# A change to a kernel

A Trainium2 kernel in Tile. Each change is traced through the code before it is run; then its result is given, and at the end why.

## The inputs

From the reference program:

~~~python
D_MODEL = 1024
BATCH = 1
SEQ = 1024
DEPTH = 1
MEM_LEN = 256
GLA_HEADS = 4
GLA_DK = 64
GLA_DV = 128
GLA_RANK = 16
GLA_TAU = 16.0
GLA_CHUNK = 64
GLA_QK = GLA_HEADS * GLA_DK
GLA_V = GLA_HEADS * GLA_DV
FOX_HEADS = 4
FOX_HD = 128
FOX_W = FOX_HEADS * FOX_HD
FOX_BLOCK = 128
MEM_HEADS = 4
MEM_HD = 128
MEM_W = MEM_HEADS * MEM_HD
N_BRANCH = 3
BRANCH_W = 512
D_FF = -(-8 * D_MODEL // (3 * 256)) * 256
EPS = 1e-6
IN_SIZES = (GLA_QK, GLA_QK, GLA_V, GLA_V, GLA_RANK,
            FOX_W, FOX_W, FOX_W, FOX_HEADS,
            MEM_W,
            N_BRANCH * D_MODEL)
IN_WIDTH = sum(IN_SIZES)
IN_OFFSETS = tuple(int(o) for o in np.cumsum(IN_SIZES)[:-1])
kernel_name = "hybrid_gla_fox_mem_parallel_trunk"
_drawn_inputs = setup_inputs
def setup_inputs(seed: int = 0) -> dict:
    key = jax.random.key(seed)
    ks = jax.random.split(key, 24)
    L, D = DEPTH, D_MODEL
    def nrm(k, shape, scale):
        return jax.random.normal(k, shape, jnp.float32) * scale
    def gain(k, shape):
        return 1.0 + 0.02 * jax.random.normal(k, shape, jnp.float32)
    return {
        "x": nrm(ks[0], (BATCH, SEQ, D), 1.0),
        "mem": nrm(ks[1], (BATCH, MEM_LEN, D), 1.0),
        "g_mix": gain(ks[2], (L, D)),
        "w_in": nrm(ks[3], (L, D, IN_WIDTH), D ** -0.5),
        "w_gla_a2": nrm(ks[4], (L, GLA_RANK, GLA_QK), GLA_RANK ** -0.5),
        "b_gla_a": nrm(ks[5], (L, GLA_QK), 0.1),
        "g_gla_out": gain(ks[6], (L, GLA_V)),
        "b_fox_f": nrm(ks[7], (L, FOX_HEADS), 0.1),
        "g_fox_q": gain(ks[8], (L, FOX_HD)),
        "g_fox_k": gain(ks[9], (L, FOX_HD)),
        "g_mem": gain(ks[10], (L, D)),
        "w_mem_kv": nrm(ks[11], (L, D, 2 * MEM_W), D ** -0.5),
        "g_mem_q": gain(ks[12], (L, MEM_HD)),
        "g_mem_k": gain(ks[13], (L, MEM_HD)),
        "b_gate": nrm(ks[14], (L, N_BRANCH * D), 0.1),
        "w_branch": nrm(ks[15], (L, N_BRANCH, BRANCH_W, D), BRANCH_W ** -0.5),
        "w_out": nrm(ks[16], (L, D, D), D ** -0.5),
        "g_ffn": gain(ks[17], (L, D)),
        "w_ffn_gate": nrm(ks[18], (L, D, D_FF), D ** -0.5),
        "w_ffn_up": nrm(ks[19], (L, D, D_FF), D ** -0.5),
        "w_ffn_down": nrm(ks[20], (L, D_FF, D), D_FF ** -0.5),
    }
def setup_inputs(seed=0):
    import zlib
    import numpy as np
    out = dict(_drawn_inputs(seed))
    spreads = {}
    factors = {'g_mix': 3.068,
     'b_gla_a': 3.701,
     'g_gla_out': 8.0,
     'b_fox_f': 5.207,
     'g_fox_q': 8.0,
     'g_fox_k': 8.0,
     'g_mem': 8.0,
     'g_mem_q': 8.0,
     'g_mem_k': 8.0,
     'b_gate': 3.035,
     'g_ffn': 11.713}
    for name, (base, spread) in spreads.items():
        noise = np.random.default_rng([zlib.crc32(name.encode()), seed]).standard_normal(out[name].shape)
        drawn = base * np.exp(spread * noise) if base else spread * noise
        out[name] = __import__('jax').numpy.asarray(drawn.astype(out[name].dtype))
    for name, factor in factors.items():
        out[name] = (out[name] * factor).astype(out[name].dtype)
    return out
~~~

## The kernel

This version passes the check below. Parts that the changes do not touch are left out, as marked.

~~~python
from contextlib import ExitStack
import concourse.bass as bass
import concourse.tile as tile
from concourse import mybir
F32 = mybir.dt.float32
F32R = mybir.dt.float32r
AF = mybir.ActivationFunctionType
ALU = mybir.AluOpType
PSUM = bass.MemoryType.PSUM
DRAM = bass.MemoryType.DRAM
P = 128
S = 1024
D = 1024
KT = 8
M = 256
DFF = 2816
NF = DFF // P
EPS = 1e-6
H2 = (slice(0, 512), slice(512, 1024))
NP = NF // 2
# ... lines 21 to 27 left out
class Lanes:
    def __init__(self):
        self.t, self.lanes, self.n = 0.0, [], 0
    def add(self, gen, rank, filler=False):
        self.n += 1
        self.lanes.append([(filler, rank, self.n), gen, 0.0, None])
        self.lanes.sort(key=lambda x: x[0])
    def run(self, fillers=False):
        while any(fillers or not x[0][0] for x in self.lanes):
# ... lines 37 to 39 left out
            go = [x for x in self.lanes if x[3] is None]
# ... lines 41 to 55 left out
def trunk(tc, xT, memT, wT, wmkv, wmq0, wmq1, wgv, wfox, a2, par, cst, wbr, wout, wfg, wfu, wfd, outT):
    nc = tc.nc
    root = ExitStack()
# ... lines 59 to 61 left out
    cp = pool(root, "const")
# ... lines 63 to 67 left out
    ident = cs[:, 0:P]
    tri = cs[:, P:2 * P]
    after = cs[:, 3 * P:]
    ones = cp.tile([P, P], F32, name="ones")
    mhalf = cp.tile([P, 1], F32, name="mhalf")
    rc = cp.tile([P, KT], F32, name="rc")
    def rsqrt_(out, x, n, inv):
        nc.vector.tensor_scalar(out, x, inv, EPS, ALU.mult, ALU.add)
        nc.gpsimd.tensor_tensor(out, out, mhalf.broadcast_to([P, n]), ALU.pow)
    def row_factors(ssqs, bank, rcol, rb, dg):
        ps = bank()
# ... lines 79 to 87 left out
        for sl in H2:
# ... lines 89 to 101 left out
    hl = [hp_.tile([P, S], F32R, name=f"hl{k}") for k in range(KT)]
# ... lines 103 to 107 left out
    factors = []
# ... lines 109 to 111 left out
        raw = ts_.tile([P, S], F32, tag="raw", bufs=2, name="raw")
        hi = ts_.tile([P, S], F32R, tag="whi", bufs=2, name="whi")
        lo = ts_.tile([P, S], F32R, tag="wlo", bufs=2, name="wlo")
# ... lines 115 to 118 left out
    def t_mm(ps, hi, lo, k, sl, kw=None):
        kw = k if kw is None else kw
        ks = slice(kw * P, (kw + 1) * P)
# ... lines 122 to 144 left out
        raw = tm_.tile([P, 768], F32, tag="raw", bufs=2, name="raw")
        hi = tm_.tile([P, 768], F32R, tag="whi", bufs=5, name="whi")
        lo = tm_.tile([P, 768], F32R, tag="wlo", bufs=5, name="wlo")
# ... lines 148 to 151 left out
    def strip_lane(src, evac):
        w = [tm_load(src[:, sl], 512) for sl in H2]
        pst = [bank("pm", 2), bank("pm", 2)]
# ... lines 155 to 163 left out
        for h, sl in enumerate(H2):
            evac(h, sl, pst[h])
        yield 0, LAG["strip"]
    def mem_group(src, evac):
        pst = [bank("pm", 2), bank("pm", 2)]
# ... lines 169 to 181 left out
    def group_lane(src, n, nm, evac, gate=None):
# ... lines 183 to 196 left out
        nc.scalar.activation(hi, ps, AF.Copy, scale=g)
# ... lines 198 to 213 left out
    ssq = [sp.tile([P, S], F32, name="ssq"), ts_.tile([P, S], F32, tag="gz", bufs=1, name="ssq_b")]
# ... lines 215 to 218 left out
    def w0_load(pl, src, n, *tags):
        raw, hi, lo = (pl.tile([P, n], t, tag=tag, bufs=b, name="w0") for t, tag, b in tags)
        def part(a, b, c):
            nc.sync.dma_start(raw[:, a:b], src[:, c + a:c + b])
            nc.vector.tensor_copy(hi[:, a:b], raw[:, a:b])
            nc.vector.tensor_tensor(lo[:, a:b], raw[:, a:b], hi[:, a:b].bitcast(F32), ALU.subtract)
# ... lines 225 to 229 left out
    for k in range(KT):
        xr = sp.tile([P, S], F32, tag="xr", bufs=5, name="xr")
        g = pr[:, C_GMIX + k:C_GMIX + k + 1]
        for sl in H2 if k == 0 else (slice(0, S),):
# ... lines 234 to 247 left out
        sq = sp.tile([P, S], F32, tag="sq", bufs=2, name="sq") if k > 1 else ssq[k]
# ... lines 249 to 256 left out
    z0 = [sp.tile([P, S], F32, tag="sq", bufs=2, name="z0") for j in range(2)]
    for j in range(2):
        for h, sl in enumerate(H2):
# ... lines 260 to 263 left out
        yield from row_factors(ssq[:1], lambda: bank("at", 3), rc, rbc, sp.tile([P, S], F32, tag="xr", bufs=5, name="diag"))
# ... lines 265 to 273 left out
    def mem_lane():
        for q in range(2):
# ... lines 276 to 280 left out
            sq = sp.tile([P, 4, M], F32, tag="xr", bufs=5, name="msq")
# ... lines 282 to 285 left out
        ps = bank("at", 3)
# ... lines 287 to 289 left out
        ready = []
# ... lines 291 to 318 left out
    lanes.add(gate_lane(range(2, 24)), 9, filler=True)
# ... lines 320 to 358 left out
    def cross_lane(units):
        for h, u in units:
            yield lambda: qT[h, u // 2][2] if (h, u // 2) in qT else None
            qa, qb, _ = qT[h, u // 2]
# ... lines 363 to 404 left out
        yield from group_lane(wmq1, M, KT, mq_evac(1), gate=lambda m: 0 if crossed[0] >= (3 if m < 4 else 7) else None)
# ... lines 406 to 420 left out
    at = [gp.tile([P, 512], F32, name=f"at{i}") for i in range(2)]
# ... lines 422 to 433 left out
    def gla_pair(pair):
# ... lines 435 to 437 left out
        for sl in H2:
# ... lines 439 to 442 left out
        nc.scalar.activation(e, e, AF.Exp, scale=-1.0)
# ... lines 444 to 446 left out
        for sl in H2:
            nc.vector.tensor_tensor_scan(cum[:, sl], smask, z[:, sl], 0.0, ALU.mult, ALU.add)
        last = chunks(cum)[:, :, 63:64]
# ... lines 450 to 456 left out
        gate = [gp.tile([P, S], F32, tag="gate", bufs=2, name="gate") for h in range(2)]
# ... lines 458 to 467 left out
        nc.scalar.activation(eb, eb, AF.Exp, scale=1.0 / 16)
        nc.vector.tensor_tensor(ko, kk, eb, ALU.mult)
        ec = gp.tile([P, S], F32, tag="gt", bufs=3, name="ec")
        nc.scalar.activation(ec, cum, AF.Exp, scale=-1.0 / 16)
        nc.vector.tensor_tensor(kk, kk, ec, ALU.mult)
        ea = gp.tile([P, S], F32, tag="gt", bufs=3, name="ea")
        nc.scalar.activation(ea, cum, AF.Exp, scale=1.0 / 16)
# ... lines 475 to 498 left out
        for hf in range(2):
# ... lines 500 to 547 left out
            def out_norm(hf=hf, osb=osb, oss=oss):
# ... lines 549 to 552 left out
                for h in range(2):
                    yield lambda h=h: 0 if len(gated) > h else None
                    ps = bank("at", 3)
                    for t in range(4):
                        nc.tensor.transpose(ps[:, t * P:(t + 1) * P], osb[:, h, t, :], ident)
                    gsl = gate[h][:, H2[hf]]
                    hd = pair * 2 + h
                    nc.vector.scalar_tensor_tensor(gsl, ps, gs[:, hd:hd + 1], gsl, ALU.mult, ALU.mult)
                    nc.sync.dma_start(y_d[hd][:, H2[hf]], gsl)
                    yield 430, LAG["bank"]
                ends.append(lanes.t)
            lanes.add(out_norm(), 0)
        yield lambda: 0 if len(ends) == 2 else None
    def forget_lane():
        z, e = (gp.tile([P, KT, 4], F32, name=f"lf{i}") for i in range(2))
        nc.vector.tensor_tensor(z, gf[:, :, 16:20], pr[:, C_BF:C_BF + 4].unsqueeze(1).broadcast_to([P, KT, 4]), ALU.add)
        nc.scalar.activation(e, z, AF.Abs)
        nc.scalar.activation(e, e, AF.Exp, scale=-1.0)
# ... lines 571 to 574 left out
        nc.vector.scalar_tensor_tensor(z, z, 0.0, e, ALU.min, ALU.subtract)
        nc.vector.tensor_copy(lf, z.unsqueeze(1).broadcast_to([P, 4, KT, 4]))
# ... lines 577 to 581 left out
        ps = bank("at", 3)
        nc.tensor.matmul(ps[:, :P], after, fl(lf), start=True, stop=False)
        nc.tensor.matmul(ps[:, :P], ones, fl(later), start=False, stop=True)
        rs = gp.tile([P, 2 * P], F32, name="rs")
        nc.scalar.copy(rs[:, :P], ps[:, :P])
        yield 430, 1500
        ps = bank("at", 3)
        nc.tensor.transpose(ps[:, :P], rs[:, :P], ident)
        nc.scalar.copy(rs[:, P:], ps[:, :P])
# ... lines 591 to 595 left out
    G.close()
    F = ExitStack()
    fp = pool(F, "fox", side="right")
    identr = fp.tile([P, P], F32R, name="identr")
    negr = fp.tile([P, P], F32R, name="negr")
    nc.gpsimd.tensor_copy(identr, ident)
# ... lines 602 to 604 left out
    def fox_evac(h):
        now, out = {}, qkv[h]
        def evac(m, ps):
            t = m % 4
            if t == 0:
                now["raw"] = fp.tile([P, 4, M], F32, tag="qk", bufs=2, name="qk")
                now["ss"] = fp.tile([P, 8], F32, tag="ss", bufs=2, name="ss")
                out["v"].append((fp.tile([P, 4, P], F32R, tag="vh", bufs=3, name="vh"),
# ... lines 613 to 615 left out
            nc.scalar.activation(raw[:, t, :], ps[:, :M], AF.Copy, scale=r)
# ... lines 617 to 619 left out
            if t == 3:
                def queries_keys():
                    rsqrt_(ss, ss, 8, 1.0 / P)
                    rv = raw.rearrange("p t (h c) -> p (t h) c", c=P)
                    nc.vector.tensor_tensor(rv, rv, ss.unsqueeze(2).broadcast_to([P, 8, P]), ALU.mult)
                    yield 0, LAG["fox_q"]
                    for w, (nm, g, bufs) in enumerate((("q", gs[:, 4:5], 2), ("k", pr[:, C_FK:C_FK + 1], 3))):
                        ps2 = bank("at", 3)
                        for i in range(4):
                            nc.tensor.transpose(ps2[:, i * P:(i + 1) * P], raw[:, i, w * P:(w + 1) * P], ident)
# ... lines 630 to 632 left out
                        out[nm].append((a, b, lanes.t + LAG["split"]))
# ... lines 634 to 636 left out
    def fox_proj_lane():
        for h in range(4):
            def gate(m, h=h):
                if m % 4:
                    return 0
                return 0 if done[0] >= (4 * h - 2 if m == 0 else 4 * h) else None
            yield from group_lane(wfox[h], 384, KT, fox_evac(h), gate=gate)
    def fox_lane():
        tail = None
        for h in range(4):
            for j in range(4):
# ... lines 648 to 651 left out
                nc.sync.dma_start(R[:, :W].rearrange("p (t k) -> p t k", k=P), r_d[j:j + 1, :2 * j + 2, h, :].broadcast_to([P, 2 * j + 2, P]))
                nc.gpsimd.tensor_tensor(R[:, W - P:W], R[:, W - P:W], cs[:, 2 * P:3 * P], ALU.add)
                pp = []
                for t in range(2):
# ... lines 656 to 662 left out
                    for c in range(nch):
                        n = min(512, w - c * 512)
                        ka, kb = kvq["k"][c][:2]
                        ps = bank("at", 3)
# ... lines 667 to 671 left out
                        cc = slice(c * 512, c * 512 + n)
                        nc.vector.tensor_tensor_reduce(sc[:, cc], ps[:, :n], R[:, cc], 1.0,
                                                       -3.0e38 if c == 0 else mx[:, c - 1:c], ALU.add, ALU.max, mx[:, c:c + 1])
                        yield 3 * max(n, 256) / 2.4 + 54, 0
                    nc.vector.tensor_scalar(mx[:, 2:3], mx[:, nch - 1:nch], -1.0, None, ALU.mult)
                    nc.scalar.activation(sc[:, :w], sc[:, :w], AF.Exp, bias=mx[:, 2:3], accum_out=sm)
                    nc.vector.reciprocal(sm, sm)
                    nc.vector.tensor_scalar(sc[:, :w], sc[:, :w], sm, None, ALU.mult)
                    pp.append(sc)
# ... lines 681 to 686 left out
                for kp in range(j + 2):
                    if kp <= j:
                        pt = bank("at", 3)
                        n = 512 if kp < j else 384
                        for kb in range(2):
                            for t in range(2):
                                if kp == j and kb == 1 and t == 0:
                                    continue
                                c = kb * M + t * P if n == 512 or kb == 0 else M
                                ks = (2 * kp + kb) * P
                                nc.tensor.transpose(pt[:, c:c + P], pp[t][:, ks:ks + P], ident)
                        a = fp.tile([P, 512], F32R, tag="pa", bufs=2, name="pa")
                        b = fp.tile([P, 512], F32R, tag="pb", bufs=2, name="pb")
                        nc.scalar.copy(a[:, :n], pt[:, :n])
                        nc.vector.tensor_tensor(b[:, :n], pt[:, :n], a[:, :n].bitcast(F32), ALU.subtract)
                        def pv(h=h, j=j, kp=kp, n=n, a=a, b=b, o=o, v=kvq["v"]):
                            for kb in range(2):
                                va, vb = (x[:, (2 * kp + kb) % 4, :] for x in v[(2 * kp + kb) // 4])
                                sl = slice(kb * M, min(n, kb * M + M))
# ... lines 706 to 709 left out
                            if kp == j:
                                y = fp.tile([P, M], F32, tag="y", bufs=2, name="y")
                                nc.scalar.copy(y, o)
                                nc.sync.dma_start(y_d[4 + h][:, j * M:(j + 1) * M], y)
                        wait.append((pv, lanes.t + 428 + LAG["fox_pt"]))
# ... lines 715 to 730 left out
    F.close()
    TM.close()
    lanes.run(True)
    def load_split(pl, src, n, tag, rb, hb, lb=None):
        raw = pl.tile([P, n], F32, tag=tag + "r", bufs=rb, name="raw")
        nc.sync.dma_start(raw, src)
        hi = pl.tile([P, n], F32R, tag=tag + "h", bufs=hb, name="hi")
        lo = pl.tile([P, n], F32R, tag=tag + "l", bufs=lb or hb, name="lo")
        nc.scalar.copy(hi, raw)
        nc.vector.tensor_tensor(lo, raw, hi.bitcast(F32), ALU.subtract)
        return hi, lo
    def mm3(pst, hi, lo, xs, first, last, more=False):
        for ps, (a, _) in zip(pst, xs):
            nc.tensor.matmul(ps, hi, a, start=first, stop=False, skip_group_check=more)
        for ps, (_, b) in zip(pst, xs):
            nc.tensor.matmul(ps, hi, b, start=False, stop=False, skip_group_check=more)
        for ps, (a, _) in zip(pst, xs):
# ... lines 748 to 758 stand in the diff
        raw = yp.tile([P, S], F32, tag="yr", bufs=2, name="raw")
        nc.sync.dma_start(raw, src)
        y_n[0] += 1
        if y_n[0] % 5 == 0:
            return split(fifth(), fifth(), raw)
        return split(yp.tile([P, S], F32R, tag="yh", bufs=4, name="hi"), yp.tile([P, S], F32R, tag="yl", bufs=4, name="lo"),
                     raw)
    def split(hi, lo, raw):
        nc.scalar.copy(hi, raw)
        nc.vector.tensor_tensor(lo, raw, hi.bitcast(F32), ALU.subtract)
        return hi, lo
# ... lines 770 to 783 stand in the diff
            for jj in range(4):
# ... lines 785 to 791 stand in the diff
                    for k in range(4):
                        c = (j2 * 4 + k) * P
                        mm3(pst, hi[:, c:c + P], lo[:, c:c + P], [(ys[k][0][:, s], ys[k][1][:, s]) for s in H2],
# ... lines 795 to 879 stand in the diff
            if first:
                self.at = {"A11": (*first, 0), "A12": (*first, 512)}
        def load(self):
            self.ra, self.rb = w4(), w4()
            nc.sync.dma_start(self.ra, self.src[:, 0:S])
            nc.sync.dma_start(self.rb, self.src[:, S:2 * S])
        def a(self):
# ... lines 887 to 943 stand in the diff
        banks = {}
        for i, (bk, an, bn) in enumerate(SEQ):
            first = bk not in banks
            if first:
                banks[bk] = bank8()
            ps = banks[bk]
            for k in range(nk):
                (ah, al), (bh, bl) = A(an, k), B(bn, k)
                mm3([ps], ah, al, [(bh, bl)], first and k == 0, k == nk - 1, not first)
                if k == nk - 1:
                    reads[i](ps)
                yield
    hB = lambda name, k: hops[name, k]
    class Pair:
# ... lines 958 to 963 stand in the diff
                nc.scalar.copy(t[i][l], ps)
            return read
        def plus(self, t, i, l, then):
            def read(ps):
                add(t[i][l], ps, t[i][l])
                then(i, l)
            return read
        def reads(self, t, then, last):
            return [self.keep(t, 0, 0), self.plus(t, 0, 0, then), self.keep(t, 0, 1), self.keep(t, 1, 1),
# ... lines 973 to 991 stand in the diff
            sub(t4, b21, t2)
            for i, t in enumerate((b11, b21, t2, t1, t3, b22, t4)):
                nc.gpsimd.dma_start(act_d[p][i], t)
    class Sums:
        def __init__(self, p):
            self.p, ta, tb = p, w4(), w4()
            self.t = [t[:, s] for t in (ta, tb) for s in H2]
            for o in range(4):
                nc.sync.dma_start(self.t[o].rearrange("p (j c) -> p j c", c=P),
                                  wfd[:, p, :, o, :].rearrange("j p c -> p j c"))
        def make(self):
            a11, a12, a22, a21 = self.t
            add(a22, a21, a22)
            sub(a21, a11, a21)
            sub(a11, a22, a11)
            sub(a12, a12, a11)
            for o, t in enumerate((a11, a22, a21, a12)):
                nc.gpsimd.dma_start(sum_d[self.p][:, :, o, :].rearrange("j p c -> p j c"),
                                    t.rearrange("p (j c) -> p j c", c=P))
    ORDER = ("B11", "B21", "T2", "T1", "T3", "B22", "T4")
    acc = [[None, None] for j in range(KT)]
# ... lines 1013 to 1062 stand in the diff
            ops[x] = split(hi, lo, lo.bitcast(F32))
        del raw[:k]
# ... lines 1065 to 1155 stand in the diff
                              wfd[jj, p0:p0 + n, :, 0:2, :].rearrange("n p o c -> p n o c"))
            for w in range(2):
                for q in range(n):
                    nc.sync.dma_start(self.raws[1 + w][:, q, :].rearrange("p (o c) -> p o c", c=P),
                                      sum_d[p0 + q][jj, :, 2 * w:2 * w + 2, :])
            nc.sync.dma_start(self.raws[3], wfd[jj, p0:p0 + n, :, 2, :].rearrange("n p c -> p n c"))
# ... lines 1162 to 1168 stand in the diff
                    "A22": (3, 0)}[name]
            return tuple(t[:, k, o:o + P] for t in self.hl[w])
    steps = [(b, jj, sum(DOWN[:b]), n) for b, n in enumerate(DOWN) for jj in range(4)]
    share = lambda i, n: 7 * n * (i + 1) // 11 - 7 * n * i // 11
    da = tc.manual_schedule(engines={mybir.EngineType.DVE, mybir.EngineType.Activation})
    da.__enter__()
    pairs += [Pair() for p in range(2, NP)]
    strip = [g0, u0, g1] + [Strip(w[p]) for p in range(1, NP) for w in (wfg, wfu)][1:]
    strip[3].load()
    for n in range(2, 2 * NP):
        p, up = n // 2, n % 2
        end = n == 2 * NP - 1
        q = q2 if n == 2 else pairs[p].up(strip[n].get) if up else pairs[p].gate(strip[n].get)
        nxt = None if end else strip[n + 1]
        if end:
# ... lines 1184 to 1193 stand in the diff
                sums.make()
            if i == 0 and up and p == 4:
                sums = Sums(0)
            if i == 3 and up and p == 4:
                sums.make()
            if end:
                left(name, 4)
                if i in (2, 4, 5, 6):
                    wts.part()
                if i > 1:
                    part(share(i - 2, DOWN[0]))
            else:
                if i == 2:
                    nxt.a()
                if i == 4:
                    nxt.b()
                if i == 5:
                    nxt.c_sums()
                    nxt.d()
                if i == 6:
                    nxt.c()
# ... lines 1215 to 1220 stand in the diff
        wts = Weights(*steps[s_ + 1][1:]) if s_ + 1 < len(steps) else None
        j1, j2 = jj, jj + 4
        if b == 1:
            xs = {j: w4() for j in (j1, j2)}
            for j, x in xs.items():
                for h, sl in enumerate(H2):
                    nc.sync.dma_start(x[:, sl], x_d[j][h])
        if jj == 1 and not end:
            need(p0 + n, DOWN[b + 1])
        def into(j, h, done):
            def read(ps):
                if acc[j][h] is None:
                    acc[j][h] = cell("acc")
                    nc.scalar.copy(acc[j][h], ps)
                    return
                t = acc[j][h]
                add(t, ps, t)
                if done and end:
                    nc.sync.dma_start(outT[j][:, H2[h]], t)
            return read
        q = products(w.get, lambda name, k: ops[name, p0 + k], n,
                     [into(j1, 0, False), into(j1, 0, True), into(j1, 1, False), into(j2, 1, False),
                      into(j2, 1, True), into(j1, 1, True), into(j2, 0, True)])
        for i, (_, _, name) in enumerate(SEQ):
            go(q, n)
            if jj == 0 and i < 6:
                part(share(5 + i, n))
            if jj == 3 and not end:
                left(name, n)
            if s_ == 1 and i == 1:
                pairs[NP - 1].store(NP - 1)
            if b == 1 and i in (3, 5):
                j = j1 if i == 3 else j2
                for h, sl in enumerate(H2):
                    add(acc[j][h], acc[j][h], xs[j][:, sl])
            if wts and i in (2, 4, 5, 6):
                wts.part()
            if i > 1 and jj == 3 and not end:
                part(share(i - 2, DOWN[b + 1]))
        go(q)
    da.__exit__(None, None, None)
    pe.__exit__(None, None, None)
    root.close()
def kernel(**inputs):
# ... lines 1265 to 1268 left out
    cc = np.ascontiguousarray
    def strips(w):
        k, n = w.shape[0] // P, w.shape[1] // P
        return cc(w.reshape(k, P, n, P).transpose(2, 1, 0, 3)).reshape(n, P, k * P)
    def group(w):
        return cc(w.reshape(4, 2, P, w.shape[1]).transpose(0, 2, 1, 3)).reshape(4, P, 2 * w.shape[1])
    def pairs(w):
        n = w.shape[1] // 256
        return cc(w.reshape(2, 4, P, n, 2, P).transpose(3, 2, 4, 0, 1, 5)).reshape(n, P, 2 * S)
    cols = lambda v: cc(v.reshape(-1, P).T)
# ... lines 1279 to 1282 left out
    sl = lambda v, i, n=P: v[:, i * n:(i + 1) * n]
# ... lines 1284 to 1287 left out
    cst[:, 2 * P:3 * P] = np.where(idx[None, :] > idx[:, None], -1e30, 0.0)
# ... lines 1289 to 1293 left out
    ins = {
        "xT": cc(a["x"][0].T).reshape(KT, P, S),
        "memT": cc(a["mem"][0].T.reshape(2, 4, P, M).transpose(0, 2, 1, 3)),
        "wT": np.concatenate([strips(np.concatenate([sl(gq, p), sl(gk, p), sl(gg, 2 * p), sl(gg, 2 * p + 1)], axis=1))
                              for p in range(2)] + [strips(bg)]),
        "wmkv": np.stack([group(sl(a["w_mem_kv"][0], g, M)) for g in (0, 2, 1, 3)]),
        "wmq0": group(np.concatenate([mq[:, :M], ga1, ff], axis=1)),
        "wmq1": group(mq[:, M:]),
        "wgv": np.stack([group(sl(gv, p, M)) for p in range(2)]),
        "wfox": np.stack([group(np.concatenate([sl(fq, h), sl(fk, h), sl(fv, h)], axis=1)) for h in range(4)]),
# ... lines 1304 to 1311 stand in the diff
                  .transpose(3, 1, 2, 0, 4)),
    }
    nc = bacc.Bacc("TRN2", target_bir_lowering=False, num_devices=1)
    aps = [nc.dram_tensor(f"in_{n}", v.shape, mybir.dt.from_np(v.dtype), kind="ExternalInput").ap()
           for n, v in ins.items()]
    aps.append(nc.dram_tensor("outT", (KT, P, S), F32, kind="ExternalOutput").ap())
    with tile.TileContext(nc, schedule_with_timeline_sim=True) as tc:
        trunk(tc, *aps)
    r = run_bass_kernel_spmd(nc, [{f"in_{n}": v for n, v in ins.items()}], core_ids=[0])
    return cc(r.results[0]["outT"].reshape(D, S).T).reshape(1, S, D)
~~~

## The check

Each version is built for the chip and then run in the instruction-level simulator with its race detector on. The run must end, and the outputs must be finite and agree with the reference within bounds. A version can fail by a data race, a semaphore race, a deadlock, NaN or inf, wrong values, a read of memory that it has not written, or a refusal by the build. The simulator fills memory that was never written with NaN and refuses most reads of bytes that still belong to an earlier tile. Tile gives a tile its slot at its first write; tiles of one tag take their slots in the order in which the code first writes them, while other ready work may be reordered; a deadlock over slots is found when the kernel is built.

## Change 1, to the kernel above

~~~diff
--- before.py
+++ after.py
@@ -748,11 +748,15 @@
             nc.tensor.matmul(ps, lo, a, start=False, stop=last, skip_group_check=more)
     A.close()
     ap_ = pool(root, "acc", side="right")
+    fp_ = pool(root, "factors", side="right")
+    rb = fp_.tile([P, S], F32, name="rb")
+    nc.gpsimd.memset(rb, 0.0)
     Y = ExitStack()
     wp = pool(Y, "wstage", side="right")
     load_w = lambda src: load_split(wp, src, S, "w", 2, 2)
     yp = pool(Y, "y", side="right")
     y5 = pool(Y, "y5", side="right")
+    wx = pool(Y, "w_first", side="right")
     fifth = lambda: y5.tile([P, S], F32R, tag="fifth", bufs=2, name="fifth")
     y_n = [0]
     def load_y(src):
@@ -770,14 +774,25 @@
     ps8 = pool(root, "ps8", space=PSUM)
     bank8 = lambda: ps8.tile([P, 512], F32, tag="ps", bufs=8, name="ps")
     xp = pool(root, "weights")
-    four = lambda tag, dt=F32R: xp.tile([P, S], dt, tag=tag, bufs=2, name=tag)
-    two = lambda tag, dt=F32R, name=None: xp.tile([P, 512], dt, tag=tag, bufs=2, name=name or tag)
-    cell = lambda name: ap_.tile([P, 512], F32, tag="cell", bufs=18, name=name)
-    acc = [[cell("acc") for h in range(2)] for k in range(KT)]
-    BM = ExitStack()
-    mp = pool(BM, "merged")
-    mgh = [mp.tile([P, S], F32R, name=f"mgh{k}") for k in range(KT)]
-    mgl = [mp.tile([P, S], F32R, name=f"mgl{k}") for k in range(KT)]
+    one = lambda pl, tag, dt=F32R, n=1, w=S: pl.tile([P, w], dt, tag=tag, bufs=n, name=tag)
+    a4 = lambda: (one(xp, "ah"), one(xp, "al"))
+    s2_ = lambda: (one(xp, "s2h"), one(xp, "s2l"))
+    hp1 = pool(root, "h2a")
+    hp2 = pool(root, "h2b")
+    RING = {"B11": hp1, "B21": hp1, "T2": hp2, "T1": hp2}
+    slot = lambda name: tuple(RING[name].tile([P, 512], F32R, tag=name + x, bufs=4, name=name + x) for x in "hl")
+    cell = lambda name: ap_.tile([P, 512], F32, tag="cell", bufs=16, name=name)
+    add = lambda o, a, b: nc.vector.tensor_tensor(o, a, b, ALU.add)
+    sub = lambda o, a, b: nc.vector.tensor_tensor(o, a, b, ALU.subtract)
+    mul = lambda o, a, b: nc.vector.tensor_tensor(o, a, b, ALU.mult)
+    cells = lambda name: {(j, h): cell(name) for js, h in ((range(4), 0), (range(4), 1), (range(4, 8), 1), (range(4, 8), 0))
+                          for j in js}
+    am = cells("am")
+    mg = {}
+    def half_split(name, k, raw):
+        mg[name, k] = hi, lo = slot(name)
+        nc.scalar.activation(hi, raw, AF.Copy, scale=0.5)
+        nc.vector.scalar_tensor_tensor(lo, raw, 0.5, hi.bitcast(F32), ALU.mult, ALU.subtract)
     def merge_lane():
         for n, br in enumerate((2, 0, 1)):
             ys = [load_y(y_d[br * 4 + k]) for k in range(4)]
@@ -785,7 +800,7 @@
                 tgs = [wp.tile([P, S], F32, tag="tg", bufs=2, name="tg") for j2 in range(2)]
                 hi, lo = load_w(wbr[br, jj])
                 for j2 in range(2):
-                    j = jj * 2 + j2
+                    j = jj + 4 * j2
                     tg = tgs[j2]
                     nc.sync.dma_start(tg, tg_d[br * 8 + j])
                     pst = [bank8(), bank8()]
@@ -795,85 +810,45 @@
                             k == 0, k == 3)
                     for h, s in enumerate(H2):
                         if n == 0:
-                            nc.vector.scalar_tensor_tensor(acc[j][h], tg[:, s], 1.0, pst[h], ALU.add, ALU.mult)
+                            nc.vector.scalar_tensor_tensor(am[j, h], tg[:, s], 1.0, pst[h], ALU.add, ALU.mult)
                         else:
                             nc.vector.scalar_tensor_tensor(tg[:, s], tg[:, s], 1.0, pst[h], ALU.add, ALU.mult)
-                            nc.gpsimd.tensor_tensor(acc[j][h], acc[j][h], tg[:, s], ALU.add)
-                        if n == 2:
-                            nc.scalar.activation(mgh[j][:, s], acc[j][h], AF.Copy, scale=0.5)
-                            nc.vector.scalar_tensor_tensor(mgl[j][:, s], acc[j][h], 0.5, mgh[j][:, s].bitcast(F32),
-                                                           ALU.mult, ALU.subtract)
+                            nc.gpsimd.tensor_tensor(am[j, h], am[j, h], tg[:, s], ALU.add)
+                    if n == 2 and j2 == 0:
+                        m11, m12 = am[jj, 0], am[jj, 1]
+                        half_split("B11", jj, m11)
+                        sub(m11, m12, m11)
+                        half_split("T1", jj, m11)
+                    if n == 2 and j2 == 1:
+                        m21, m22 = am[jj + 4, 0], am[jj + 4, 1]
+                        half_split("B21", jj, m21)
+                        sub(m11, m22, m11)
+                        half_split("T2", jj, m11)
+                        sub(m12, m22, m12)
+                        sub(m21, m21, m11)
     merge_lane()
-    wout0 = four("l4"), four("l4")
-    raw = wp.tile([P, S], F32, tag="wr", bufs=2, name="raw")
-    nc.sync.dma_start(raw, wout[0])
-    nc.scalar.copy(wout0[0], raw)
-    nc.vector.tensor_tensor(wout0[1], raw, wout0[0].bitcast(F32), ALU.subtract)
+    wo_a, wo_s = a4(), s2_()
+    ra = wp.tile([P, S], F32, tag="wr", bufs=2, name="raw")
+    rb_, sa = (one(wx, "wx", F32, 2) for i in range(2))
+    nc.sync.dma_start(ra, wout[0][:, 0:S])
+    nc.sync.dma_start(rb_, wout[0][:, S:2 * S])
+    split(*wo_a, ra)
+    add(sa[:, 512:], rb_[:, :512], rb_[:, 512:])
+    sub(sa[:, :512], sa[:, 512:], ra[:, :512])
+    split(*wo_s, sa)
     Y.close()
-    hp1 = pool(root, "h2a", side="right")
+    hp3 = pool(root, "h2c", side="right")
+    RING.update({n: hp3 for n in ("T3", "B22", "T4")})
+    xq = pool(root, "weights2", side="right")
+    s3_ = lambda: (one(xq, "s3h"), one(xq, "s3l"))
+    d2_ = lambda: (one(xq, "d2h", n=2, w=512), one(xq, "d2l", n=2, w=512))
     ws = pool(root, "wstage2", side="right")
-    a4 = lambda: (ws.tile([P, S], F32R, tag="ah", bufs=1, name="ah"), ws.tile([P, S], F32R, tag="al", bufs=1, name="al"))
-    w4 = lambda: ws.tile([P, S], F32, tag="w4", bufs=6, name="w4")
-    h4 = lambda: four("h4")
-    l4 = lambda: four("l4")
-    h2 = lambda: two("h2")
-    l2 = lambda: two("l2")
-    add = lambda o, a, b: nc.vector.tensor_tensor(o, a, b, ALU.add)
-    sub = lambda o, a, b: nc.vector.tensor_tensor(o, a, b, ALU.subtract)
-    mul = lambda o, a, b: nc.vector.tensor_tensor(o, a, b, ALU.mult)
+    w4 = lambda dt=F32: ws.tile([P, S], dt, tag="w4", bufs=6, name="w4")
     x_d = [[dp.tile([P, 512], F32, name=f"x_d{j}_{h}") for h in range(2)] for j in range(KT)]
     act_d = [dp.tile([7, P, 512], F32, name=f"act_d{p}") for p in range(NP)]
     sum_d = [dp.tile([4, P, 4, P], F32, name=f"sum_d{p}") for p in range(NP)]
-    x1 = [[None, None] for j in range(KT)]
     hops = {}
     gain = lambda k: pr[:, C_GFFN + k:C_GFFN + k + 1]
-    wo = {0: wout0}
-    def out_w(i):
-        if i < 2 * KT:
-            raw = w4()
-            nc.sync.dma_start(raw, wout[i % KT])
-            wo[i] = split(*(a4() if i % 3 == 1 else (h4(), l4())), raw)
-    out_w(1)
-    def out_half(h):
-        sl = H2[h]
-        ssq = two("l2", F32, "ssq")
-        for j in range(KT):
-            x1[j][h] = x = cell("x1")
-            nc.sync.dma_start(x, xT[j][:, sl])
-            out_w(h * KT + j + 2)
-            hi, lo = wo.pop(h * KT + j)
-            ps = bank8()
-            for k in range(KT):
-                ks = slice(k * P, (k + 1) * P)
-                mm3([ps], hi[:, ks], lo[:, ks], [(mgh[k][:, sl], mgl[k][:, sl])], k == 0, k == KT - 1)
-            add(x, x, ps)
-            nc.gpsimd.dma_start(x_d[j][h], x)
-            sq = two("h2", F32, "sq") if j else ssq
-            nc.scalar.activation(sq, x, AF.Square)
-            if j:
-                add(ssq, ssq, sq)
-            yield ssq
-    def half_factors(ssq):
-        rcol = cp.tile([P, 4], F32, tag="rcol", bufs=2, name="rcol")
-        dg = two("h2", F32, "dg")
-        ps = bank8()
-        for t in range(4):
-            nc.tensor.matmul(ps[:, t:t + 1], ssq[:, t * P:(t + 1) * P], ones[:, 0:1], start=True, stop=True)
-        rsqrt_(rcol, ps[:, :4], 4, 1.0 / D)
-        nc.vector.tensor_tensor(dg.rearrange("p (t c) -> p t c", c=P), ident.unsqueeze(1).broadcast_to([P, 4, P]),
-                                rcol.unsqueeze(2).broadcast_to([P, 4, P]), ALU.mult)
-        yield
-        ps = bank8()
-        nc.tensor.matmul(ps, ones, dg, start=True, stop=True)
-        yield ps
-    def hop(pl, tag, n, src):
-        return split(pl.tile([P, 512], F32R, tag=tag + "h", bufs=n, name=tag + "h"),
-                     pl.tile([P, 512], F32R, tag=tag + "l", bufs=n, name=tag + "l"), src)
-    def early(src):
-        raw = w4()
-        nc.sync.dma_start(raw, src[:, 0:S])
-        return split(ep.tile([P, S], F32R, tag="eh", bufs=2, name="eh"),
-                     ep.tile([P, S], F32R, tag="el", bufs=2, name="el"), raw)
     class Strip:
         def __init__(self, src, first=None):
             self.src, self.at = src, {}
@@ -887,57 +862,30 @@
             if not self.at:
                 h, l = split(*a4(), self.ra)
                 self.at = {"A11": (h, l, 0), "A12": (h, l, 512)}
-        def b(self, own=True):
+        def b_sums(self):
             sa, ra, rb_ = w4(), self.ra, self.rb
             self.s2, s1 = sa[:, :512], sa[:, 512:]
             add(s1, rb_[:, :512], rb_[:, 512:])
             sub(self.s2, s1, ra[:, :512])
-            h, l = split(*((h4(), l4()) if own else a4()), sa)
+            return sa
+        def b(self, own=True):
+            sa = self.b_sums()
+            h, l = split(*(s2_() if own else a4()), sa)
             self.at.update({"S2": (h, l, 0), "S1": (h, l, 512)})
         def c_sums(self):
             self.sb = w4()
             sub(self.sb[:, 512:], self.ra[:, 512:], self.s2)
             sub(self.sb[:, :512], self.ra[:, :512], self.rb[:, :512])
-        def c(self):
-            h, l = split(h4(), l4(), self.sb)
+        def c(self, own=True):
+            h, l = split(*(s3_() if own else s2_()), self.sb)
             self.at.update({"S3": (h, l, 0), "S4": (h, l, 512)})
         def d(self):
-            h, l = split(h2(), l2(), self.rb[:, 512:])
+            h, l = split(*d2_(), self.rb[:, 512:])
             self.at["A22"] = (h, l, 0)
         def get(self, name, k):
             h, l, o = self.at[name]
             o += k * P
             return h[:, o:o + P], l[:, o:o + P]
-    for ssq in out_half(0):
-        if ssq is not None and x1[1][0] is None:
-            E = ExitStack()
-            ep = pool(E, "early", side="right")
-    fac = half_factors(ssq)
-    for j, ssq in enumerate(out_half(1)):
-        if j == 0:
-            next(fac)
-        if j == 1:
-            rb = next(fac)
-        if 1 <= j <= 4:
-            for k in (2 * j - 2, 2 * j - 1):
-                x = x1[k][0]
-                nc.vector.scalar_tensor_tensor(x, x, gain(k), rb, ALU.mult, ALU.mult)
-                hops["B11" if k < 4 else "B21", k % 4] = hop(hp1, "ha", 8, x)
-        if j == 4:
-            e1 = early(wfu[0])
-        if j == 5:
-            e2 = early(wfg[1])
-        if j == 6:
-            g0 = Strip(wfg[0])
-            g0.load()
-            g0.a()
-        x = x1[j][1]
-        nc.scalar.activation(x, x, AF.Copy, scale=gain(j))
-        if j > 3:
-            sub(x, x, x1[j - 4][1])
-    fac = half_factors(ssq)
-    BM.close()
-    hp2 = pool(root, "h2b")
     SEQ = (("b", "A11", "B11"), ("a", "A12", "B21"), ("b", "S2", "T2"), ("c", "S1", "T1"), ("b", "S3", "T3"),
            ("c", "S4", "B22"), ("b", "A22", "T4"))
     def products(A, B, nk, reads):
@@ -958,6 +906,7 @@
         def __init__(self):
             self.g = [[None, None], [None, None]]
             self.u = [[None, None], [None, None]]
+            self.T = None
         def keep(self, t, i, l):
             def read(ps):
                 t[i][l] = cell("t")
@@ -973,19 +922,38 @@
                     self.plus(t, 1, 1, then), self.plus(t, 0, 1, then), last]
         def gate(self, w):
             g = self.g
+            def then(i, l):
+                def act():
+                    t, r = g[i][l], rb[:, H2[l]]
+                    mul(t, t, r)
+                    nc.scalar.activation(t, t, AF.Silu)
+                    nc.gpsimd.tensor_tensor(t, t, r, ALU.mult)
+                if late is None:
+                    act()
+                else:
+                    late.append(act)
             def last(ps):
-                g[1][0] = cell("t")
-                nc.scalar.activation(g[1][0], ps, AF.Silu)
-            return products(w, hB, 4, self.reads(g, lambda i, l: nc.scalar.activation(g[i][l], g[i][l], AF.Silu), last))
+                t, r = cell("t"), rb[:, H2[0]]
+                g[1][0] = t
+                mul(t, ps, r)
+                nc.scalar.activation(t, t, AF.Silu)
+                nc.gpsimd.tensor_tensor(t, t, r, ALU.mult)
+            return products(w, hB, 4, self.reads(g, then, last))
         def up(self, w):
             g, u = self.g, self.u
             def last(ps):
                 u[1][0] = cell("t")
                 mul(u[1][0], ps, g[1][0])
-            return products(w, hB, 4, self.reads(u, lambda i, l: mul(u[i][l], u[i][l], g[i][l]), last))
+            def then(i, l):
+                act = lambda: mul(u[i][l], u[i][l], g[i][l])
+                if late is None:
+                    act()
+                else:
+                    late.append(act)
+            return products(w, hB, 4, self.reads(u, then, last))
         def store(self, p):
             (b11, b12), (b21, b22) = self.u
-            t1, t2, t3, t4 = (cell("T") for i in range(4))
+            t1, t2, t3, t4 = self.T or [cell("T") for i in range(4)]
             sub(t1, b12, b11)
             sub(t2, b22, t1)
             sub(t3, b22, b12)
@@ -1013,50 +981,21 @@
     ops = {}
     wanted = []
     raw = []
-    free = {"ha": 0, "hb": 0, "hc": 0}
+    free = dict.fromkeys(ORDER, 0)
     def feed():
         for x in list(wanted):
             name, p = x
-            pl, tag, n = ring(name)
-            if free[tag]:
-                free[tag] -= 1
+            if free[name]:
+                free[name] -= 1
                 wanted.remove(x)
-                hi = pl.tile([P, 512], F32R, tag=tag + "h", bufs=n, name=tag + "h")
-                lo = pl.tile([P, 512], F32R, tag=tag + "l", bufs=n, name=tag + "l")
+                hi, lo = slot(name)
                 nc.sync.dma_start(lo.bitcast(F32), act_d[p][ORDER.index(name)])
                 raw.append((x, hi, lo))
     def need(p0, n):
         wanted.extend((name, p) for _, _, name in SEQ for p in range(p0, p0 + n))
         feed()
     def left(name, n):
-        free[ring(name)[1]] += n
-        feed()
-    def part(k=99):
-        for x, hi, lo in raw[:k]:
-            ops[x] = split(hi, lo, lo.bitcast(F32))
-        del raw[:k]
-    ORDER = ("B11", "B21", "T2", "T1", "T3", "B22", "T4")
-    acc = [[None, None] for j in range(KT)]
-    ops = {}
-    wanted = []
-    raw = []
-    free = {"ha": 0, "hb": 0, "hc": 0}
-    def feed():
-        for x in list(wanted):
-            name, p = x
-            pl, tag, n = ring(name)
-            if free[tag]:
-                free[tag] -= 1
-                wanted.remove(x)
-                hi = pl.tile([P, 512], F32R, tag=tag + "h", bufs=n, name=tag + "h")
-                lo = pl.tile([P, 512], F32R, tag=tag + "l", bufs=n, name=tag + "l")
-                nc.sync.dma_start(lo.bitcast(F32), act_d[p][ORDER.index(name)])
-                raw.append((x, hi, lo))
-    def need(p0, n):
-        wanted.extend((name, p) for _, _, name in SEQ for p in range(p0, p0 + n))
-        feed()
-    def left(name, n):
-        free[ring(name)[1]] += n
+        free[name] += n
         feed()
     def part(k=99):
         for x, hi, lo in raw[:k]:
@@ -1065,91 +1004,166 @@
     def go(gen, n=99):
         for _ in zip(range(n), gen):
             pass
+    ve = tc.manual_schedule(engines={mybir.EngineType.DVE, mybir.EngineType.Activation})
+    ve.__enter__()
+    wo = [Strip(w) for w in wout]
+    wo[0].at = {"A11": (*wo_a, 0), "A12": (*wo_a, 512), "S2": (*wo_s, 0), "S1": (*wo_s, 512)}
+    g0, u0, g1 = Strip(wfg[0]), Strip(wfu[0]), Strip(wfg[1])
     pairs = [Pair(), Pair()]
-    g0.b()
-    g0.c_sums()
-    g0.c()
-    g0.d()
-    u0, g1 = Strip(wfu[0], e1), Strip(wfg[1], e2)
-    q0, q1, q2 = pairs[0].gate(g0.get), pairs[0].up(u0.get), pairs[1].gate(g1.get)
-    def raw_lo(name, k, raw):
-        pl, tag, n = ring(name)
-        hi = pl.tile([P, 512], F32R, tag=tag + "h", bufs=n, name=tag + "h")
-        lo = pl.tile([P, 512], F32R, tag=tag + "l", bufs=n, name=tag + "l")
-        nc.scalar.copy(hi, raw)
-        hops[name, k] = hi, lo
-        return lambda: sub(lo, raw, hi.bitcast(F32))
-    def staggered(name, work, between=None):
-        last = None
-        for k in range(4):
-            raw = work(k)
-            lo = raw_lo(name, k, raw)
-            if last:
-                last()
-            last = lo
-            if between and k == 1:
-                between()
-        last()
-    def t2_sum(k):
-        t3, t2 = x1[k + 4][1], t2s[k]
-        mul(t3, t3, rb)
-        add(t2, t3, x1[k][0])
-        return t2
-    def t1_sum(k):
-        b12, t1 = x1[k][1], x1[k][0]
-        mul(b12, b12, rb)
-        sub(t1, b12, t1)
-        return t1
-    def b22_sum(k):
-        add(x1[k][1], x1[k + 4][1], x1[k][1])
-        return x1[k][1]
-    def t4_sum(k):
-        sub(x1[k + 4][0], x1[k + 4][0], t2s[k])
-        return x1[k + 4][0]
-    ve = tc.manual_schedule(engines={mybir.EngineType.DVE})
-    ve.__enter__()
-    go(q0, 4)
-    next(fac)
-    go(q0, 4)
-    rb = next(fac)
-    t2s = [t[:, s] for t in (w4(), w4()) for s in H2]
-    ring = lambda name: RING.get(name, (hp2, "hb", 16))
-    RING = {"B11": (hp1, "ha", 8), "B21": (hp1, "ha", 8)}
-    staggered("T2", t2_sum)
-    go(q1, 8)
+    late = []
+    x1 = cells("x1")
+    def load_x(j, h, eng=nc.sync):
+        eng.dma_start(x1[j, h], xT[j][:, H2[h]])
+    def ready(j, h):
+        x, sl = x1[j, h], H2[h]
+        nc.gpsimd.dma_start(x_d[j][h], x)
+        sq = bank8()
+        nc.scalar.activation(sq, x, AF.Square)
+        add(rb[:, sl], rb[:, sl], sq)
+        nc.scalar.activation(x, x, AF.Copy, scale=gain(j))
+    def out_reads(j):
+        def plus(i, h, last):
+            def read(ps):
+                x = x1[j + 4 * i, h]
+                add(x, x, ps)
+                if last:
+                    ready(j + 4 * i, h)
+            return read
+        return [plus(0, 0, False), plus(0, 0, True), plus(0, 1, False), plus(1, 1, False), plus(1, 1, True),
+                plus(0, 1, True), plus(1, 0, True)]
+    def op(name, k, raw):
+        hops[name, k] = split(*slot(name), raw)
+    def ops_of(name, ks, make=None):
+        where = {"B11": (0, 0), "T1": (0, 0), "T2": (0, 0), "T3": (0, 1), "B21": (4, 0), "T4": (4, 0), "B22": (4, 1)}
+        j, h = where[name]
+        lo = None
+        for k in ks:
+            raw = x1[k + j, h]
+            if make:
+                make(k)
+            hi, l = hops[name, k] = slot(name)
+            nc.scalar.copy(hi, raw)
+            if lo:
+                lo()
+            lo = lambda l=l, raw=raw, hi=hi: sub(l, raw, hi.bitcast(F32))
+        lo()
+    t1 = lambda k: sub(x1[k, 0], x1[k, 1], x1[k, 0])
+    t2 = lambda k: sub(x1[k, 0], x1[k + 4, 1], x1[k, 0])
+    t3 = lambda k: sub(x1[k, 1], x1[k + 4, 1], x1[k, 1])
+    t4 = lambda k: sub(x1[k + 4, 0], x1[k + 4, 0], x1[k, 0])
+    first = range(3)
+    wo[0].load()
+    load_x(0, 0)
+    for k in range(4):
+        half_split("T3", k, am[k, 1])
+    load_x(0, 1, nc.gpsimd)
+    wo[1].load()
+    mB = lambda name, k: mg[name, k]
+    e1 = None
+    for n in range(4):
+        q = products(wo[n].get, mB, 4, out_reads(n))
+        nxt = wo[n + 1] if n < 3 else g0
+        for i, (_, _, name) in enumerate(SEQ):
+            go(q, 4)
+            if n == 0 and i == 0:
+                wo[0].b_sums()
+                wo[0].c_sums()
+                wo[0].c()
+            if n == 0 and i == 1:
+                for k in range(4):
+                    half_split("B22", k, am[k + 4, 1])
+                load_x(4, 1, nc.gpsimd)
+                wo[0].d()
+            if n == 0 and i == 3:
+                for k in range(4):
+                    half_split("T4", k, am[k + 4, 0])
+                load_x(4, 0, nc.gpsimd)
+            if n == 3:
+                if i == 0:
+                    ops_of("B11", first)
+                if i == 1:
+                    ops_of("B21", first)
+                if i == 2:
+                    ops_of("B11", [3])
+                if i == 3:
+                    e1 = w4(F32R), w4(F32R)
+                    nc.sync.dma_start(e1[1].bitcast(F32), wfu[0][:, 0:S])
+                    ops_of("T1", first, t1)
+                    split(*e1, e1[1].bitcast(F32))
+                    u0.at = {"A11": (*e1, 0), "A12": (*e1, 512)}
+            if i == 2:
+                nxt.a()
+            if i == 4:
+                nxt.b()
+            if n == 3 and i == 4:
+                ops_of("T2", first, t2)
+            if i == 5:
+                nxt.c_sums()
+                nxt.d()
+            if i == 6 and n < 3:
+                nxt.c()
+            for m in [1] if n == 0 and i == 3 else [2] if n == 0 and i == 6 else [3] if n == 1 and i == 2 else []:
+                for j, h in ((m, 0), (m, 1), (m + 4, 1), (m + 4, 0)):
+                    load_x(j, h)
+            if i == 6 and n < 3:
+                (wo[n + 2] if n < 2 else g0).load()
+        go(q)
+    q0, q1, q2 = pairs[0].gate(g0.get), pairs[0].up(u0.get), None
+    rcol = cp.tile([P, KT], F32, name="rcol")
     u0.load()
-    u0.b(False)
-    staggered("T1", t1_sum)
-    go(q2, 8)
-    E.close()
-    hp3 = pool(root, "h2c")
-    RING["T4"] = (hp3, "hc", 4)
+    ops_of("T1", [3], t1)
+    ops_of("B21", [3])
+    ops_of("T2", [3], t2)
     go(q0, 4)
     go(q1, 4)
-    staggered("T3", lambda k: x1[k + 4][1])
-    u0.c_sums()
+    ps = bank8()
+    for t in range(KT):
+        nc.tensor.matmul(ps[:, t:t + 1], rb[:, t * P:(t + 1) * P], ones[:, 0:1], start=True, stop=True)
+    rsqrt_(rcol, ps[:, :KT], KT, 1.0 / D)
+    ops_of("T3", range(4), t3)
+    nc.vector.tensor_tensor(rb.rearrange("p (t c) -> p t c", c=P), ident.unsqueeze(1).broadcast_to([P, KT, P]),
+                            rcol.unsqueeze(2).broadcast_to([P, KT, P]), ALU.mult)
     go(q0, 4)
     go(q1, 4)
-    staggered("B22", b22_sum, lambda: (u0.c(), u0.d()))
+    pst = [bank8(), bank8()]
+    for ps, sl in zip(pst, H2):
+        nc.tensor.matmul(ps, ones, rb[:, sl], start=True, stop=True)
+    for ps, sl in zip(pst, H2):
+        nc.scalar.copy(rb[:, sl], ps)
+    u0.b(False)
+    g0.c()
+    go(q0, 4)
+    late.pop(0)()
+    go(q0, 4)
+    ops_of("B22", range(4))
+    for act in late:
+        act()
+    late = None
+    u0.c_sums()
+    go(q1, 8)
+    u0.c(False)
+    u0.d()
+    g1.load()
+    go(q0, 4)
+    ops_of("T4", range(4), t4)
+    go(q1, 4)
+    g1.a()
     go(q0, 4)
     go(q1, 4)
-    staggered("T4", t4_sum)
-    go(q0, 4)
-    go(q1, 4)
-    g1.load()
     g1.b()
     go(q0, 4)
     go(q1, 4)
     g1.c_sums()
+    g1.d()
     g1.c()
-    g1.d()
     ve.__exit__(None, None, None)
+    q2 = pairs[1].gate(g1.get)
     class Weights:
         def __init__(self, jj, p0, n):
             self.n = n
             three = lambda t: t[:, :n * 2 * P].rearrange("p (n c) -> p n c", c=2 * P)
-            one = lambda t: t[:, :n * P].rearrange("p (n c) -> p n c", c=P)
-            self.forms = [three] * 3 + [one]
+            single = lambda t: t[:, :n * P].rearrange("p (n c) -> p n c", c=P)
+            self.forms = [three] * 3 + [single]
             self.raws = [f(w4()) for f in self.forms]
             self.hl = []
             nc.sync.dma_start(self.raws[0].rearrange("p n (o c) -> p n o c", c=P),
@@ -1162,7 +1176,7 @@
         def part(self):
             i = len(self.hl)
             f = self.forms[i]
-            h, l = (f(t) for t in (a4() if i == 0 else (h4(), l4()) if i < 3 else (h2(), l2())))
+            h, l = (f(t) for t in (a4, s2_, s3_, d2_)[i]())
             self.hl.append(split(h, l, self.raws[i]))
         def get(self, name, k):
             w, o = {"A11": (0, 0), "A12": (0, P), "S2": (1, 0), "S1": (1, P), "S3": (2, 0), "S4": (2, P),
@@ -1184,10 +1198,8 @@
             wts = Weights(*steps[0][1:])
             need(0, DOWN[0])
         for i, (_, _, name) in enumerate(SEQ):
-            if n == 2 and i < 2:
-                continue
             go(q, 4)
-            if i == (2 if n == 2 else 0) and not up:
+            if i == 0 and not up:
                 pairs[p - 1].store(p - 1)
                 sums = Sums(p)
             if i == 3 and not up:
@@ -1215,6 +1227,7 @@
                     if n + 2 < 2 * NP:
                         strip[n + 2].load()
         go(q)
+    pairs[NP - 1].T = [cell("T") for i in range(4)]
     for s_, (b, jj, p0, n) in enumerate(steps):
         end = p0 + n == NP
         w = wts
@@ -1304,8 +1317,8 @@
         "a2": cc(a["w_gla_a2"][0]),
         "par": cc(par),
         "cst": cst,
-        "wbr": cc(a["w_branch"][0].reshape(3, 4, P, 4, 2, P).transpose(0, 3, 2, 4, 1, 5)).reshape(3, 4, P, S),
-        "wout": strips(a["w_out"][0]),
+        "wbr": cc(a["w_branch"][0].reshape(3, 4, P, 2, 4, P).transpose(0, 4, 2, 3, 1, 5)).reshape(3, 4, P, S),
+        "wout": cc(a["w_out"][0].reshape(2, 4, P, 2, 4, P).transpose(4, 2, 3, 0, 1, 5)).reshape(4, P, 2 * S),
         "wfg": pairs(a["w_ffn_gate"][0]),
         "wfu": pairs(a["w_ffn_up"][0]),
         "wfd": cc(a["w_ffn_down"][0].reshape(NP, 2, P, 2, 4, P)[:, [0, 1, 1, 0], :, [0, 0, 1, 1]]
~~~

### Trace

**1. The diff, hunk by hunk.**
- Right-side pool `fp_` with `rb` [128,1024] F32, set to zero on GpSimd; staging pool `wx`.
- The old tags `h4`, `l4`, `h2`, `l2` and the `merged` pool go. Tags `ah`, `al`, `s2h`, `s2l` arrive with one buffer each, with rings `hp1` and `hp2` holding four `h` and four `l` slots per operand name. `cell` goes from `bufs=18` to `bufs=16`. `am` is 16 cells.
- `merge_lane`: j is `jj + 4 * j2`, and the T sums are made in place in `am`.
- Output projection: the first weight strip is staged in `wx`, and `hp3`, `xq` (`s3`, `d2`) and `ws` (`w4`, six buffers) are new. `out_half`, `half_factors`, `hop` and `early` are removed.
- `Strip`: `b_sums` and `c(own)` are added.
- `Pair`: the row factor is applied after the product, with a `late` list; `T` is added.
- `feed` and `left` count free slots by operand name; a duplicated block is removed.
- New main sequence: `wo` strips, `x1` of 16 cells, `ops_of`, then `q0` and `q1`. DVE and Activation are both under `manual_schedule`.
- `Weights` uses the new tags, the skip for `n == 2` goes, `pairs[NP - 1].T` is made early, and the `wbr` and `wout` host layouts change.

**2. Host layouts.** Does the new strip order match the reads? `wout` becomes [n, p, out-half, in-half, k, c], so columns 0:512 are A11, 512:1024 are A12, and the next 1024 are A21 then A22. That is what `ra` and `rb` hold, and `out_reads` writes row tile `j + 4 * i`. `wbr` becomes [br, jj, p, j2, k, c], read at `c = (j2 * 4 + k) * P` with output tile jj+4·j2. Both agree.

**3. In-place sums in the merge.** With n=2, jj=0: B11 is split, then m11 = m12−m11 (T1), split. At j2=1, B21 is split, m11 = m22−T1 (T2), split; m12 = m22−m12 (T3); m21 = m21−T2 (T4). Later `half_split("T3", k, am[k, 1])`, `am[k + 4, 1]` for B22 and `am[k + 4, 0]` for T4 pick up those values. The triples for jj=1 to 3 are separate cells. The algebra of `SEQ` gives C12 from i=2 and i=5, C22 from i=3 and i=4, and C21 from i=6, as `out_reads` lists them.

**4. The row factor.** Do the writes of `rb` precede the reads? The memset gives zeros, and `add(rb[:, sl], rb[:, sl], sq)` sums eight squares per half. `sq` is an F32 PSUM tile written by ScalarE and is the only PSUM input of the VectorE add, which the Trainium skill's PSUM page allows. Eight one-column matmuls share a bank; each start clears bits, not data, and each column is finished by its own single matmul, so nothing is lost. The diagonal overwrites `rb`, the ones matmul broadcasts it, and two copies bring it back. `late.pop(0)()` comes after those copies. Gate becomes silu(G·r)·r and up stays U, so the product is U·r·silu(G·r). This closes.

**5. Weight tags with one buffer.** For n=0, `nxt.a()` at i=2 needs `ah`, last read at i=1; `nxt.b()` at i=4 needs `s2`, last read at i=3; `nxt.c()` at i=6 needs `s3`, last read at i=5. Later `u0.b(False)` takes `ah` after q0's i=1, `u0.c(False)` takes `s2` after q0's i=3, and `g1.a()` takes `ah` after q1's i=3. `w4`: g0's `sb`, two `e1` tiles, u0's `ra` and `rb`, then `sa` make six of six; u0's `sb` follows q1's i=1, the last read of `e1`. These close.

**6. Cells from `am` to `x1`.** `x1` takes 16 slots. After the merge, `am[0..3, 0]` are dead, which admits `load_x(0, 0)`. Splits of T3, B22 and T4 release twelve more before the remaining loads at n=0 (m=1, m=2) and n=1 (m=3). By n=1, i=2 all 16 slots hold `x1`, and no other cell is needed while the four `wo` strips run.

**7. Cells when the FFN starts.** Who holds the 16 slots when q0 first asks for one? After the `wo` loop come `ops_of("T1", [3], t1)`, `B21 [3]`, `T2 [3]`, then `go(q0, 4)`. `go` draws four yields; at k=3 `reads[0](ps)` runs before the yield. That read is `keep(0, 0)`: `t[i][l] = cell("t")`, then `nc.scalar.copy(t[i][l], ps)`. It is a 17th cell of a tag with 16.

Later accesses of the `x1` cells, by group of four:
- `x1[k, 0]` holds T2 and is read by `t4`, `sub(x1[k + 4, 0], x1[k + 4, 0], x1[k, 0])`, after `go(q1, 8)`.
- `x1[k + 4, 0]` is read and written there too.
- `x1[k, 1]` is read by `t3` and by the T3 copy, after both i=0 products.
- `x1[k + 4, 1]` is read by `t3` and by `ops_of("B22", range(4))`.

All 16 have a later reader, so none is released. `go(q1, 4)` then wants an 18th.

**8. Can something later on the page free a slot first?** The earliest releases are `x1[k, 1]`, after `nc.scalar.copy(hi, raw)` and the `lo` subtraction of T3. That copy is on Activation, behind the `keep` copy. The added line `manual_schedule(engines={mybir.EngineType.DVE, mybir.EngineType.Activation})` leaves both engines in the order written, as its name states; the Trainium skill's PSUM page describes ScalarE and VectorE queues as strict FIFO. The T3 subtraction on DVE needs `hi` from that same blocked copy, and `t4` on DVE stands behind it. So the `keep` copy waits for a slot whose release waits for the `keep` copy. The removed version had 18 cells: 16 for `x1` and two for these first products, and the 4 KiB of `rb` equals exactly the two cells dropped.

**9. Remaining places.** `slot` rings: `ops_of("B11", first)` follows wo[3]'s i=0, B21 follows i=1, T1 follows i=3, T2 follows i=4, and T3 and B22 come after the strip, so each finds released slots. `free` is keyed by names that `left(name, 4)` uses. `late = None` is set after the pending actions run. Nothing fails earlier.

**10. Forecast.** The fault first met is the 17th `cell` at q0's first `keep`, with 16 live `x1` tiles and both freeing engines in written order. A cycle over slots is found at the build. The reservation is that a builder free to move the T3 copies ahead of `keep` on Activation would escape it, which the manual order argues against. The forecast is a deadlock.

Verdict before the run: it deadlocks (chance of passing: 9 in 100).

### Result

The version deadlocked.

~~~text
DeadlockException: Deadlock detected!
Tile t_9143 (needed by I-9144, InstTensorCopy from kernel.py::913) is waiting for a slot of tag 'cell' of pool 'acc' (bufs=16); all of that tag's slots are held by x1_8394, x1_8395, x1_8396, x1_8397, x1_8398, x1_8399, x1_8400, x1_8401, x1_8402, x1_8403, x1_8404, x1_8405, x1_8406, x1_8407, x1_8408, x1_8409.
If the tiles on a line above must be live at the same time, raise bufs= for their tag or give some of them another tag.
  line 1331, in kernel: with tile.TileContext(nc, schedule_with_timeline_sim=True) as tc:
~~~

## Trying a fix

Steps 7 and 8 already found this fault. Tile t_9143 is the `keep` cell of q0's first product, and x1_8394 to x1_8409 are the sixteen live `x1` cells. Raising bufs= adds 4 KiB to pools already summing to 204 KiB beside the constants, so earlier T3 splits must free slots.

~~~diff
--- before.py
+++ after.py
@@ -1115,4 +1115,5 @@
     ops_of("B21", [3])
     ops_of("T2", [3], t2)
+    ops_of("T3", range(4), t3)
     go(q0, 4)
     go(q1, 4)
@@ -1121,5 +1122,4 @@
         nc.tensor.matmul(ps[:, t:t + 1], rb[:, t * P:(t + 1) * P], ones[:, 0:1], start=True, stop=True)
     rsqrt_(rcol, ps[:, :KT], KT, 1.0 / D)
-    ops_of("T3", range(4), t3)
     nc.vector.tensor_tensor(rb.rearrange("p (t c) -> p t c", c=P), ident.unsqueeze(1).broadcast_to([P, KT, P]),
                             rcol.unsqueeze(2).broadcast_to([P, KT, P]), ALU.mult)
~~~

T3 needs only finished `x1` halves, after T1 and T2 have read them, and its ring is free after `wo[3]`. Its splits release four cells. The first products of q0 and q1 take two, and q0's next two keeps take the rest, leaving none until B22 releases four more before q1's keeps. T4 then releases eight. The exact fit and faults hidden later, in values or in the down projection, are the remaining risks. Chance of passing: 83 in 100.

The patched version was refused by the build.

~~~text
DOES NOT COMPILE: [INTERNAL_ERROR] [NCC_INLA001] Unhandled exception with message: === BIR verification failed ===
Reason: Instruction output is consumed by FP32r matmult I-9168 but is not rounded to FP32r
Instruction: I-9010
Opcode: DMACopy
Instruction Source: (DMACopy: I-9010)Source Kernel "kernel:"File "kernel.py",line 1090
Output index: 0
Argument AP:
Access Pattern: [[1024,128],[1,1024]]
Offset: 0
Memory Location: {w4_9009}@SB<0,110560>(128x4096)#Internal DebugInfo: <w4_9009||[128, 1024]>
[cut]
~~~

### A second try, on top of the first

The first fault is gone: the build now reaches BIR verification without naming tag `cell`, and a fault the deadlock hid shows. The cut message names w4_9009, written by DMACopy I-9010 at line 1090 and consumed by FP32r matmult I-9168. A 1024-wide DMA into `w4` storage read as FP32r fits only the new `nc.sync.dma_start(e1[1].bitcast(F32), wfu[0][:, 0:S])`. `split` later rounds that tile in place, yet the verifier still counts the DMA as an unrounded producer; why it accepts the likewise in-place `feed`, which also stood in the passing version, is not shown. A repair must land raw weights in a separate F32 tile. At n=3, i=3 `w4` holds g0's `ra` and `rb`; e1's pair and the raw tile make five of six.

~~~diff
--- before.py
+++ after.py
@@ -1088,7 +1088,8 @@
                 if i == 3:
                     e1 = w4(F32R), w4(F32R)
-                    nc.sync.dma_start(e1[1].bitcast(F32), wfu[0][:, 0:S])
+                    e1r = w4()
+                    nc.sync.dma_start(e1r, wfu[0][:, 0:S])
                     ops_of("T1", first, t1)
-                    split(*e1, e1[1].bitcast(F32))
+                    split(*e1, e1r)
                     u0.at = {"A11": (*e1, 0), "A12": (*e1, 512)}
             if i == 2:
~~~

The DMA now fills an F32 tile that no matmul reads, and both `e1` tiles are written only by the copy and the subtraction of `split`, which round to F32R. The `w4` count peaks at six when g0's `sb` joins; `e1r` is free after its split, before g0's `sb` and the loads of u0 ask for slots. The remaining risks are the same complaint about `feed`, whose in-place DMA is unchanged from the passing version, and value or race faults not yet reached. Chance of passing: 80 in 100.

The patched version passed the check.

The last run confirms that both patches together pass the check (not run on a chip). They cure the deadlock and the build's refusal, keeping 16 cells and the late row factor; the `e1r` edit was not tested alone. T3's splits now stand before the first products of q0 and q1, not after them, and `e1r` takes one more `w4` tile. By the printed code, `split` already rounded the old `e1[1]` before its matmuls, so the `e1r` edit answers the verifier and is not shown to change a value. "must free slots" is too strong: by the code, `t4` after the T2 splits would free `x1[k, 0]` as well. Raising `bufs=` was not tried, and the size of the constants rests partly on left-out lines. The second try's "must land raw weights in a separate F32 tile" is not shown either, since `feed` passes without one.

## Why change 1 failed

The rule, which the message itself states, is that a tile needs a free slot of its tag; the counts come from the code. Eighteen slots gave the first two products room beside 16 `x1` cells.

The second rule is the verifier's: it refuses an instruction whose output it counts as read by an FP32r matmul, unless that output is rounded to FP32r. Which writes it counts when a later one rounds the tile in place is not shown, as `feed` passes. The removed `early` kept to it, loading into an F32 tile and splitting into separate F32R tiles.

On a chip. The build stops while the instructions are being ordered, so no program exists and nothing reaches a chip.

The trace in hindsight. The forecast was right, and steps 7 and 8 decided it: a 17th cell, with every x1 tile still to be read.

Step 1 is false where it says "`ws` (`w4`, six buffers) are new": `ws` is an unchanged line and `w4` already had `bufs=6`; its new part is the `dt` argument. It also says that tags `ah` and `al` "arrive", but they existed in `ws` with `bufs=1` and moved to `xp`. It calls `hp3` new as well, but the pool "h2c" existed and moved to an earlier line and to the right side. It says the first weight strip is staged in `wx`, but only `rb_` and `sa` are; `ra` is staged in `wp`. None of these touches the verdict.

Step 8 rests on a guess that `manual_schedule` keeps the order written, "as its name states"; the deadlock fits it, and step 10's doubt about the T3 copies moving ahead did not come true. The trace missed a second fault, hidden by the deadlock: step 5 counts the `e1` tiles in `w4` but does not ask whether a DMA may fill a tile that an FP32r matmul reads.

To carry over. When a change cuts a tag's `bufs` to the number of tiles already live, go through the next first writes of that tag and check for each that some holder's last reader can run before it. If that first write is on an engine kept in the order written, that reader, and the work it needs, must be written before it as far as they are on the same engine.
